# A change to a kernel

A Trainium2 kernel in Tile. Each change is traced through the code before it is run; then its result is given, and at the end why.

## The inputs

From the reference program:

~~~python
D_MODEL = 1024
BATCH = 1
SEQ = 512
DEPTH = 2
MIX_WIDTH = D_MODEL
SGU_CHUNK = 128
SGU_WIDTH = MIX_WIDTH // 2
SGU_GROUPS = 4
SGU_GROUP_DIM = SGU_WIDTH // SGU_GROUPS
ATT_WIDTH = MIX_WIDTH - SGU_WIDTH
ATT_HEAD_DIM = 64
ATT_HEADS = ATT_WIDTH // ATT_HEAD_DIM
IDX_HEADS = 4
IDX_HEAD_DIM = 64
TOPK_MAX = 256
ROPE_THETA = 500000.0
ROPE_FRACTION = 4
D_FF = 2816
Q_BLOCK = 128
RMS_EPS = 1e-6
N_MOD = 9
OFF_SGU_U = 0
OFF_SGU_V = OFF_SGU_U + SGU_WIDTH
OFF_Q = OFF_SGU_V + SGU_WIDTH
OFF_K = OFF_Q + ATT_WIDTH
OFF_V = OFF_K + ATT_WIDTH
OFF_IQ = OFF_V + ATT_WIDTH
OFF_IK = OFF_IQ + IDX_HEADS * IDX_HEAD_DIM
OFF_IW = OFF_IK + IDX_HEAD_DIM
PROJ_WIDTH = OFF_IW + IDX_HEADS
DEPTH_2 = 1
MEM_LEN = 256
HEAD_DIM = 64
LRU_WIDTH = D_MODEL // 2
LRU_BLOCKS = 8
LRU_BLOCK_W = LRU_WIDTH // LRU_BLOCKS
CONV_W = 4
LRU_C = 8.0
MOBA_HEADS = 4
MOBA_WIDTH = MOBA_HEADS * HEAD_DIM
MOBA_BLOCK = 256
MOBA_TOPK = 3
Q_CHUNK = 128
MEM_HEADS = 4
MEM_WIDTH = MEM_HEADS * HEAD_DIM
def setup_inputs(seed=0):
    out = dict(first_inputs(seed))
    for name, value in second_inputs(seed + 1).items():
        if name != "x":
            out[name + "_2"] = value
    return out
def setup_inputs(seed=0):
    import zlib
    import numpy as np
    out = dict(_drawn_inputs(seed))
    spreads = {}
    factors = {'ada_b': 2.798,
     'norm_ffn1': 8.0,
     'norm_mix': 5.538,
     'sgu_b': 8.0,
     'norm_ffn2': 8.0,
     'ffn1_norm_2': 6.474,
     'mix_norm_2': 4.797,
     'mem_norm_2': 8.0,
     'lru_conv_b_2': 10.167,
     'lru_a_b_2': 64.0,
     'lru_x_b_2': 45.988,
     'moba_q_norm_2': 27.766,
     'moba_k_norm_2': 24.904,
     'mem_q_norm_2': 8.0,
     'mem_k_norm_2': 8.0,
     'ffn2_norm_2': 21.596}
    for name, (base, spread) in spreads.items():
        noise = np.random.default_rng([zlib.crc32(name.encode()), seed]).standard_normal(out[name].shape)
        drawn = base * np.exp(spread * noise) if base else spread * noise
        out[name] = __import__('jax').numpy.asarray(drawn.astype(out[name].dtype))
    for name, factor in factors.items():
        out[name] = (out[name] * factor).astype(out[name].dtype)
    return out
~~~

## The kernel

This version passes the check below.

~~~python
from contextlib import ExitStack
import numpy as np
import concourse.bass as bass
import concourse.tile as tile
from concourse import mybir
from concourse._compat import with_exitstack
F32 = mybir.dt.float32
F32R = mybir.dt.float32r
I32 = mybir.dt.int32
AF = mybir.ActivationFunctionType
ALU = mybir.AluOpType
AX = mybir.AxisListType
L = 2
D = 1024
KD = D // 128
S = 512
NTB = S // 128
FF = 2816
KF = FF // 128
KH = KF // 2
HALF = S // 2
EPS = 1e-6
NEG = -3.0e38
GONE = -3.4e38
MAGIC = 12582912.0
PC = {}
_off = 0
for _n, _w in (
    ("ada_b", L * 72), ("norm_ffn1", L * 8), ("norm_mix", L * 8), ("norm_ffn2", L * 8),
    ("final_norm", 8), ("ffn1_norm_2", 8), ("mix_norm_2", 8), ("mem_norm_2", 8), ("ffn2_norm_2", 8),
    ("conv_w", 16), ("conv_b", 4), ("a_b", 4), ("x_b", 4), ("lam", 4),
    ("qn", 1), ("kn", 1), ("mqn", 1), ("mkn", 1), ("c", 8),
):
    PC[_n] = _off
    _off += _w
NPC = _off
CC = {}
_off = 0
for _n, _w in (("ident", 128), ("ones", 1), ("head", 2), ("invf", 1), ("sign", 1), ("halfpi", 1), ("zero", 1)):
    CC[_n] = _off
    _off += _w
NCC = _off
UNITS = ("iq", "k0", "k1", "q0", "q1", "v0", "v1", "va0", "va1", "u0", "u1")
UNITS2 = ("x0", "x1", "mk", "mq", "mv", "cq", "g0", "g1")
@with_exitstack
def body(ctx, tc, x_d, pos_d, pc_d, cst_d, cb_d, al_d, ada_d, f_in_d, f_out_d, iki_d, mix_d, sguw_d,
         sgub_d, mo_d, gate_d, mem_d, memw_d, mix2_d, out_d):
    nc = tc.nc
    PE, ACT, V, GP, SP = nc.tensor, nc.scalar, nc.vector, nc.gpsimd, nc.sync
    const = ctx.enter_context(tc.tile_pool(name="const", bufs=1))
    up = ctx.enter_context(tc.tile_pool(name="u", bufs=56))
    wp = ctx.enter_context(tc.tile_pool(name="w", bufs=2))
    sp = ctx.enter_context(tc.tile_pool(name="s", bufs=8))
    pp = ctx.enter_context(tc.tile_pool(name="ps", bufs=4, space=bass.MemoryType.PSUM))
    def U(dt=F32):
        return up.tile([128, 512], dt, tag="u", name="u")
    def PS():
        return pp.tile([128, 512], F32, tag="ps", name="ps")
    def PA():
        return pp.tile([128, 512], F32, tag="pa", name="pa")
    def pull(g, us):
        while us > 0:
            c = next(g, None)
            if c is None:
                return False
            us -= c
        return True
    def drain(g):
        pull(g, 1.0e9)
    def SM(n, tag="sm", bufs=4):
        return sp.tile([128, 16], F32, tag=tag, name="sm", bufs=bufs)[:, :n]
    def f(ap):
        return ap.bitcast(F32)
    cst = const.tile([128, NCC], F32, name="cst")
    pc = const.tile([128, NPC], F32, name="pc")
    ACT.dma_start(cst, cst_d)
    ACT.dma_start(pc, pc_d)
    def cc(name, w=1):
        return cst[:, CC[name]:CC[name] + w]
    def col(name, j=0, w=1):
        return pc[:, PC[name] + j:PC[name] + j + w]
    ident = cc("ident", 128)
    ones = cc("ones")
    xt = [up.tile([128, 512], F32, tag="u", name=f"x{k}") for k in range(KD)]
    for k in range(KD):
        SP.dma_start(xt[k], x_d[k])
    bg = []
    steps = []
    def run_bg(n):
        for _ in range(n):
            if bg:
                bg.pop(0)()
    half_done = []
    def run_step():
        if half_done:
            half_done.pop()()
        if steps:
            p = steps.pop(0)
            fn = ada_piece(*p) if isinstance(p, tuple) else p()
            if fn is not None:
                half_done.append(fn)
    last_load = [None]
    def load(src, dt=F32):
        t = U(dt)
        with tc.issue_after(last_load[0]):
            SP.dma_start(t, src)
        return t
    def wload(src, n, tag="", cap=2048):
        raw = wp.tile([128, 2048], F32, tag="raw", name="raw", bufs=3)
        last_load[0] = SP.dma_start(raw[:, :n], src).ins
        hi = wp.tile([128, cap], F32R, tag="hi" + tag, name="hi", bufs=2)
        ACT.copy(hi[:, :n], raw[:, :n])
        lo = wp.tile([128, cap], F32R, tag="lo" + tag, name="lo", bufs=2)
        V.tensor_tensor(lo[:, :n], raw[:, :n], f(hi[:, :n]), op=ALU.subtract)
        return hi[:, :n], lo[:, :n]
    def mm3(out, w, x, start, stop):
        PE.matmul(out, w[0], x[0], start=start, stop=False)
        PE.matmul(out, w[0], x[1], start=False, stop=False)
        PE.matmul(out, w[1], x[0], start=False, stop=stop)
    def split(src):
        hi = U(F32R)
        ACT.copy(hi, src)
        lo = U(F32R)
        V.tensor_tensor(lo, src, f(hi), op=ALU.subtract)
        return hi, lo
    def rsqrt(v, n, tag="nw"):
        y = SM(n, tag + "y")
        t = SM(n, tag + "t")
        a = SM(n, tag + "a")
        V.tensor_scalar(y.bitcast(I32), v.bitcast(I32), -0.5, 1597463007.0, op0=ALU.mult, op1=ALU.add)
        V.tensor_scalar(a, v, -0.5, None, op0=ALU.mult)
        cols = [slice(j, j + 1) for j in range(n)] if n <= 4 else [slice(0, n)]
        for _ in range(3):
            for j in cols:
                if n <= 4:
                    V.scalar_tensor_tensor(t[:, j], y[:, j], y[:, j], a[:, j], op0=ALU.mult, op1=ALU.mult)
                else:
                    V.tensor_tensor(t, y, y, op=ALU.mult)
                    V.tensor_tensor(t, t, a, op=ALU.mult)
            for j in cols:
                V.scalar_tensor_tensor(y[:, j], t[:, j], 1.5, y[:, j], op0=ALU.add, op1=ALU.mult)
        return y
    def bcast(out, c, n=128):
        PE.matmul(out, c.to_broadcast([128, n]), ident, start=True, stop=True)
    mods = {}
    cact = const.tile([128, 8], F32, name="cact")
    ACT.activation(cact, col("c", 0, 8), AF.Silu)
    def ada_piece(l, i):
        if i == 0:
            mods[l] = const.tile([128, 72], F32, name=f"mod{l}")
        first = l == 0 and i < 8
        if first:
            parts = [U() for _ in range(4)]
            for j in range(4):
                SP.dma_start(parts[j], ada_d[l, i, :, j * 512:(j + 1) * 512])
            ws = [parts[k // 2][:, (k % 2) * 256:(k % 2 + 1) * 256] for k in range(KD)]
        else:
            raw = wp.tile([128, 2048], F32, tag="raw", name="raw", bufs=3)
            SP.dma_start(raw, ada_d[l, i])
            ws = [raw[:, k * 256:(k + 1) * 256] for k in range(KD)]
        direct = 3 if first else 0
        acc = sp.tile([128, 256], F32, tag="acc", name="acc", bufs=2)
        for k in range(KD - direct):
            if k == 0:
                V.tensor_scalar(acc, ws[k], cact[:, 0:1], None, op0=ALU.mult)
            else:
                V.scalar_tensor_tensor(acc, ws[k], cact[:, k:k + 1], acc, op0=ALU.mult, op1=ALU.add)
        def columns():
            p = PA()
            for j in range(2):
                js = slice(j * 128, (j + 1) * 128)
                for k in range(KD - direct, KD):
                    PE.matmul(p[:, j:j + 1], ws[k][:, js], cact[:, k:k + 1], start=(k == KD - direct), stop=False)
                PE.matmul(p[:, j:j + 1], acc[:, js], ones, start=(direct == 0), stop=True)
            m = mods[l]
            if i < 8:
                dst = m[:, 0:16].rearrange("p (a b) -> p a b", a=2)[:, :, i]
                b = col("ada_b", l * 72, 16).rearrange("p (a b) -> p a b", a=2)[:, :, i]
            else:
                c0 = 16 + (i - 8) * 2
                dst = m[:, c0:c0 + 2]
                b = col("ada_b", l * 72 + c0, 2)
            V.tensor_tensor(dst, p[:, 0:2], b, op=ALU.add)
        return columns
    def comp(l, c):
        return mods[l][:, c * 8:(c + 1) * 8]
    h = [None] * KD
    class Norm:
        def __init__(self, gain, shift=None, gain2=None, xo=False):
            self.gain, self.shift, self.gain2 = gain, shift, gain2
            self.ss = U()
            self.ss2 = U() if gain2 is not None else None
            self.seen = set()
        def add(self, k, sl):
            first = sl.start not in self.seen
            self.seen.update(range(sl.start, sl.stop, HALF))
            for ss, g in ((self.ss, None), (self.ss2, self.gain2)):
                if ss is None:
                    continue
                kw = {} if g is None else {"scale": g[:, k:k + 1]}
                if first:
                    ACT.activation(ss[:, sl], xt[k][:, sl], AF.Square, **kw)
                else:
                    t = U()
                    ACT.activation(t[:, sl], xt[k][:, sl], AF.Square, **kw)
                    V.tensor_tensor(ss[:, sl], ss[:, sl], t[:, sl], op=ALU.add)
        def stats(self, sl):
            n = (sl.stop - sl.start) // 128
            p = PA()
            both = self.ss2 is not None
            for q, s_ in enumerate((self.ss, self.ss2) if both else (self.ss,)):
                for j in range(n):
                    t0 = sl.start + j * 128
                    PE.matmul(p[:, q * n + j:q * n + j + 1], s_[:, t0:t0 + 128], ones, start=True, stop=True)
            v = SM(2 * n, "nv")
            V.tensor_scalar(v[:, :n], p[:, :n], 1.0 / D, EPS, op0=ALU.mult, op1=ALU.add)
            y = rsqrt(v[:, :n], n)
            self.y1, self.y, self.n = None, y, n
            if both:
                v2 = v[:, n:2 * n]
                V.tensor_scalar(v2, p[:, n:2 * n], 1.0 / D, None, op0=ALU.mult)
                V.tensor_tensor(v2, v2, y, op=ALU.mult)
                V.tensor_tensor(v2, v2, y, op=ALU.mult)
                V.tensor_scalar(v2, v2, EPS, None, op0=ALU.add)
                y2 = rsqrt(v2, n, "nx")
                V.tensor_tensor(y2, y2, y, op=ALU.mult)
                self.y1, self.y = y, y2
        def spread(self):
            def one(y):
                R = PA()
                for j in range(self.n):
                    bcast(R[:, j * 128:(j + 1) * 128], y[:, j:j + 1])
                return R[:, :self.n * 128]
            self.R = one(self.y)
            self.R1 = None if self.y1 is None else one(self.y1)
        def apply(self, k, sl):
            y = U()[:, sl]
            V.scalar_tensor_tensor(y, xt[k][:, sl], self.gain[:, k:k + 1], self.R, op0=ALU.mult, op1=ALU.mult)
            hh, hl = h[k][0][:, sl], h[k][1][:, sl]
            if self.shift is None:
                ACT.copy(hh, y)
                V.tensor_tensor(hl, y, f(hh), op=ALU.subtract)
            else:
                b = self.shift[:, k:k + 1]
                ACT.activation(hh, y, AF.Identity, bias=b)
                V.scalar_tensor_tensor(hl, y, b, f(hh), op0=ALU.add, op1=ALU.subtract)
            if self.R1 is not None:
                V.scalar_tensor_tensor(xt[k][:, sl], xt[k][:, sl], self.gain2[:, k:k + 1], self.R1,
                                       op0=ALU.mult, op1=ALU.mult)
        def alloc(self):
            for k in range(KD):
                h[k] = (up.tile([128, 512], F32R, tag="u", name="hh"), up.tile([128, 512], F32R, tag="u", name="hl"))
    A, B, ALL = slice(0, HALF), slice(HALF, S), slice(0, S)
    def job(out, w, sl, ks=range(KD)):
        for k in ks:
            mm3(out[:, sl], w(k), (h[k][0][:, sl], h[k][1][:, sl]), k == 0, k == KD - 1)
            yield 0.65 * (sl.stop - sl.start) / S
    def fm(wt, m, width, base=0):
        hi, lo = wt
        return lambda k: (hi[:, k * width + base:k * width + base + m], lo[:, k * width + base:k * width + base + m])
    def outs(mo, w, sl, rhs, nk, upd, norm):
        p = PS()
        for k in range(nk):
            a, b = rhs(k)
            mm3(p[:, sl], w(k), (a[:, sl], b[:, sl]), k == 0, k == nk - 1)
            yield 0.65 * (sl.stop - sl.start) / S
        upd(mo, p, sl)
        if norm is not None:
            norm.add(mo, sl)
    def transition(tail, rhs, nk, upd, norm, mk_jobs):
        jobs = mk_jobs()
        for mo, w in tail:
            drain(outs(mo, w, A, rhs, nk, upd, norm))
        norm.alloc()
        def rest():
            for mo, w in tail:
                yield from outs(mo, w, B, rhs, nk, upd, norm)
        def start(sl):
            for k in range(KD):
                if k + 2 < KD:
                    norm.apply(k + 2, sl)
                for o, w in jobs:
                    mm3(o[:, sl], w(k), (h[k][0][:, sl], h[k][1][:, sl]), k == 0, k == KD - 1)
                    yield 0.325
        g = rest()
        pull(g, 2.2)
        norm.stats(A)
        pull(g, 3.2)
        norm.spread()
        norm.apply(0, A)
        norm.apply(1, A)
        drain(g)
        g = start(A)
        pull(g, 2.2)
        norm.stats(B)
        R = norm.R, norm.R1
        pull(g, 3.2)
        norm.spread()
        RB = norm.R, norm.R1
        norm.R, norm.R1 = R
        drain(g)
        norm.R, norm.R1 = RB
        norm.apply(0, B)
        norm.apply(1, B)
        drain(start(B))
        return jobs
    def ffn(idx, coef, norm_out, jobs, m0, next_jobs):
        act = {}
        def gate(m, pg, pu):
            t = U()
            ACT.activation(t, pg, AF.Silu)
            V.tensor_tensor(t, t, pu, op=ALU.mult)
            act[m] = split(t)
        for m in range(m0):
            gate(m, jobs[2 * m][0], jobs[2 * m + 1][0])
        def upd(mo, p, sl):
            cf = coef if isinstance(coef, float) else coef[:, mo:mo + 1]
            V.scalar_tensor_tensor(xt[mo][:, sl], p[:, sl], cf, xt[mo][:, sl], op0=ALU.mult, op1=ALU.add)
            if norm_out is None and last:
                SP.dma_start(out_d[mo], xt[mo])
        for half in range(2):
            last = half == 1
            for m in range(max(m0, half * KH), (half + 1) * KH):
                wt = wload(f_in_d[idx, m], 2048)
                pg, pu = PS(), PS()
                drain(job(pg, fm(wt, 128, 256, 0), ALL))
                drain(job(pu, fm(wt, 128, 256, 128), ALL))
                gate(m, pg, pu)
                run_step()
            def rhs(k, half=half):
                return act[half * KH + k]
            def weights(mo):
                return fm(wload(f_out_d[idx, half, mo], KH * 128, "o", KH * 128), 128, 128)
            split_tail = last and norm_out is not None
            for mo in range(KD - 2 if split_tail else KD):
                drain(outs(mo, weights(mo), ALL, rhs, KH, upd, norm_out if last else None))
                run_step()
            if split_tail:
                return transition([(mo, weights(mo)) for mo in (KD - 2, KD - 1)], rhs, KH, upd, norm_out, next_jobs)
        return None
    def ffn_jobs(idx, n=2):
        def make():
            jobs = []
            for m in range(n):
                wt = wload(f_in_d[idx, m], 2048)
                jobs += [(PS(), fm(wt, 128, 256, 0)), (PS(), fm(wt, 128, 256, 128))]
            return jobs
        return make
    def mix_units(li, part, half_cols):
        wt = wload(mo_d[li, part, half_cols], 1024, "o", KH * 128)
        return [fm(wt, 128, 256, j * 128) for j in range(2)]
    def mix_upd(coef):
        def upd(mo, p, sl):
            cf = coef if isinstance(coef, float) else coef[:, mo:mo + 1]
            V.scalar_tensor_tensor(xt[mo][:, sl], p[:, sl], cf, xt[mo][:, sl], op0=ALU.mult, op1=ALU.add)
        return upd
    def mix_out_a(li, ca, coef):
        upd = mix_upd(coef)
        for i in range(4):
            for j, w in enumerate(mix_units(li, 0, i)):
                yield from outs(2 * i + j, w, ALL, lambda k: ca[k], 4, upd, None)
    def mix_out_b(li, cat, coef, norm_out, next_jobs):
        upd = mix_upd(coef)
        for i in range(2):
            for j, w in enumerate(mix_units(li, 1, i)):
                drain(outs(2 * i + j, w, ALL, lambda k: cat[k], 4, upd, norm_out))
        tail = [(2 * i + j, w) for i in (2, 3) for j, w in enumerate(mix_units(li, 1, i))]
        return transition(tail, lambda k: cat[k], 4, upd, norm_out, next_jobs)
    def attention(blocks, cat, fill, per):
        items = [(qb, i, hd) for qb, heads in enumerate(blocks) for i, hd in enumerate(heads)]
        st = {}
        sums = {}
        o = {}
        late = []
        def score(n):
            qb, i, (qa, ka, width, bias, scale, va) = items[n]
            if i == 0:
                sums[qb] = SM(8, "sums")
            s_ = PA()
            PE.matmul(s_[:, :width], qa, ka, start=True, stop=True)
            p = U()
            mx = SM(1, "mx")
            if bias is not None:
                V.tensor_tensor_reduce(out=p[:, :width], in0=s_[:, :width], in1=bias, scale=1.0, scalar=GONE,
                                       op0=ALU.add, op1=ALU.max, accum_out=mx)
                src = p
            else:
                V.tensor_reduce(out=mx, in_=s_[:, :width], axis=AX.X, op=ALU.max)
                src = s_
            nm = SM(1, "nm")
            V.tensor_scalar(nm, mx, -scale, None, op0=ALU.mult)
            ACT.activation(p[:, :width], src[:, :width], AF.Exp, bias=nm, scale=scale,
                           accum_out=sums[qb][:, i:i + 1])
            st[n] = p
        def turn(n):
            width = items[n][2][2]
            p = st[n]
            t = PA()
            for b in range(width // 128):
                PE.transpose(t[:, b * 128:(b + 1) * 128], p[:, b * 128:(b + 1) * 128], ident)
            pt = U()
            if n % 2:
                ACT.copy(pt[:, :width], t[:, :width])
            else:
                V.tensor_copy(pt[:, :width], t[:, :width])
            st[n] = pt
        def gather(n):
            qb, i, (qa, ka, width, bias, scale, va) = items[n]
            if i == 0:
                o[qb] = PS()
            pt = st.pop(n)
            nk = width // 128
            for b in range(nk):
                PE.matmul(o[qb][:, i * 64:(i + 1) * 64], pt[:, b * 128:(b + 1) * 128], va(b),
                          start=(b == 0), stop=(b == nk - 1))
            if i == 7:
                rs = SM(8, "rs")
                V.reciprocal(rs, sums[qb])
                on = U()
                V.tensor_tensor(on.rearrange("p (h d) -> p h d", h=8), o[qb].rearrange("p (h d) -> p h d", h=8),
                                rs.unsqueeze(2).to_broadcast([128, 8, 64]), op=ALU.mult)
                late.append((n + 2, qb, on))
        def close(qb, on):
            t = PS()
            qs = slice(qb * 128, (qb + 1) * 128)
            for j in range(4):
                PE.transpose(t[:, j * 128:(j + 1) * 128], on[:, j * 128:(j + 1) * 128], ident)
            for j in range(4):
                tj = t[:, j * 128:(j + 1) * 128]
                ACT.copy(cat[j][0][:, qs], tj)
                V.tensor_tensor(cat[j][1][:, qs], tj, f(cat[j][0][:, qs]), op=ALU.subtract)
        N = len(items)
        for n in range(N + 6):
            if n < N:
                score(n)
            pull(fill, per)
            if 2 <= n < N + 2:
                turn(n - 2)
            if 4 <= n < N + 4:
                gather(n - 4)
            while late and late[0][0] <= n - 4:
                _, qb, on = late.pop(0)
                close(qb, on)
        for _, qb, on in late:
            close(qb, on)
        drain(fill)
    cb = const.tile([128, 512], F32, name="cb")
    cos_t = const.tile([128, 512], F32, name="cos")
    sin_t = const.tile([128, 512], F32, name="sin")
    def rope_tables():
        GP.dma_start(cb, cb_d)
        pi = up.tile([128, 512], I32, tag="u", name="pi")
        GP.dma_start(pi, pos_d.to_broadcast([128, 512]))
        ang = U()
        V.tensor_copy(ang, pi)
        V.tensor_scalar(ang, ang, cc("invf"), None, op0=ALU.mult)
        n = U()
        V.tensor_scalar(n, ang, float(1.0 / (2.0 * np.pi)), MAGIC, op0=ALU.mult, op1=ALU.add)
        V.tensor_scalar(n, n, -MAGIC, None, op0=ALU.add)
        rest = 2.0 * np.pi
        for bits in (5, 13, 20, None):
            c = float(np.float32(rest)) if bits is None else float(np.floor(rest * 2.0 ** bits) / 2.0 ** bits)
            rest -= c
            V.scalar_tensor_tensor(ang, n, -c, ang, op0=ALU.mult, op1=ALU.add)
        lim = float(np.nextafter(np.float32(np.pi), np.float32(0)))
        V.tensor_scalar(ang, ang, lim, -lim, op0=ALU.min, op1=ALU.max)
        ACT.activation(sin_t, ang, AF.Sin)
        V.tensor_scalar(sin_t, sin_t, cc("sign"), None, op0=ALU.mult)
        a = U()
        ACT.activation(a, ang, AF.Abs)
        ACT.activation(cos_t, a, AF.Sin, bias=cc("halfpi"), scale=-1.0)
    SHUF = [*range(8, 16), *range(0, 8), *range(16, 32)]
    def rope(p, m=128):
        xf = U()
        ACT.copy(xf[:m], p[:m])
        sh = U()
        V.stream_shuffle(sh[:m], xf[:m], SHUF)
        V.tensor_tensor(sh[:m], sh[:m], sin_t[:m], op=ALU.mult)
        V.tensor_tensor(xf[:m], xf[:m], cos_t[:m], op=ALU.mult)
        V.tensor_tensor(xf[:m], xf[:m], sh[:m], op=ALU.add)
        return xf
    def tok_major(wts, width):
        ps = [PS() for _ in range(NTB)]
        nu = len(wts)
        per = KD // nu
        for i, get in enumerate(wts):
            hi, lo = get()
            for tb in range(NTB):
                for kk in range(per):
                    k = i * per + kk
                    ts_ = slice(tb * 128, (tb + 1) * 128)
                    hw, lw = hi[:, kk * width:(kk + 1) * width], lo[:, kk * width:(kk + 1) * width]
                    hh, hl = h[k][0][:, ts_], h[k][1][:, ts_]
                    o = ps[tb][:, :width]
                    PE.matmul(o, hh, hw, start=(k == 0), stop=False)
                    PE.matmul(o, hh, lw, start=False, stop=False)
                    PE.matmul(o, hl, hw, start=False, stop=(k == KD - 1))
                run_bg(1)
        return ps
    def fm_pair(src):
        wt = wload(src, 2048)
        r = []
        for j in range(2):
            p = PS()
            drain(job(p, fm(wt, 128, 256, j * 128), ALL))
            yield p
            run_bg(3)
    def unit(l, name):
        return mix_d[l, UNITS.index(name)]
    def mix_jobs(l):
        def make():
            wk = wload(iki_d[l], KD * 68)
            wq = wload(unit(l, "iq"), 2048)
            return [(PS()[:68], fm(wk, 68, 68)), (PS(), fm(wq, 128, 256)), (PS(), fm(wq, 128, 256, 128))]
        return make
    def token_mix(l, jobs, norm_out, coef, next_jobs):
        pk = jobs[0][0]
        raw = U()
        ACT.copy(raw[:68], pk)
        pw = PA()
        for tb in range(NTB):
            PE.matmul(pw[:, tb * 4:tb * 4 + 4], raw[:68, tb * 128:(tb + 1) * 128], ident[:68, 64:68],
                      start=True, stop=True)
        wi = SM(16, "wi")
        V.tensor_copy(wi, pw[:, :16])
        ki = rope(raw, 64)
        GP.dma_start(ki[64:128], ki[0:64])
        iq = [rope(jobs[1 + j][0]) for j in range(2)]
        score = [None] * NTB
        def idx_block(qb):
            width = (qb + 1) * 128
            sc = up.tile([128, 512], F32, tag="u", name="score")
            score[qb] = sc
            for hd in range(4):
                r = (hd % 2) * 64
                p = PA()
                PE.matmul(p[:, :width], iq[hd // 2][r:r + 64, qb * 128:(qb + 1) * 128], ki[r:r + 64, :width],
                          start=True, stop=True)
                t = U()
                ACT.activation(t[:, :width], p[:, :width], AF.Relu)
                prev = cb[:, 384 - qb * 128:512] if hd == 0 else sc[:, :width]
                V.scalar_tensor_tensor(sc[:, :width], t[:, :width], wi[:, qb * 4 + hd:qb * 4 + hd + 1], prev,
                                       op0=ALU.mult, op1=ALU.add)
        def topk(qb):
            width = (qb + 1) * 128
            sc = score[qb]
            m8 = SM(8, "m8")
            V.max(out=m8, in_=sc[:, :width])
            V.match_replace(out=sc[:, :width], in_to_replace=m8, in_values=sc[:, :width], imm_value=GONE)
        def bias(qb):
            width = (qb + 1) * 128
            sc = score[qb]
            V.tensor_scalar(sc[:, :width], sc[:, :width], 0.5 * (NEG + GONE), -1.0e30, op0=ALU.is_gt, op1=ALU.mult)
        kt, qt = [], []
        for i, n in enumerate(("k0", "k1", "q0", "q1")):
            for p in fm_pair(unit(l, n)):
                (kt if i < 2 else qt).append(rope(p))
            if i < 3:
                idx_block(i + 1)
                bg.extend([lambda qb=i + 1: topk(qb)] * 16)
                bg.append(lambda qb=i + 1: bias(qb))
        vt = []
        for p in tok_major([lambda n=n: wload(unit(l, n), 2048) for n in ("v0", "v1")], 512):
            t = U()
            ACT.copy(t, p)
            vt.append(t)
        va = []
        for p in tok_major([lambda n=n: wload(unit(l, n), 2048) for n in ("va0", "va1")], 512):
            t = U()
            ACT.activation(t, p, AF.Gelu)
            va.append(t)
        sw = load(sguw_d[l])
        GP.affine_select(out=sw, in_=sw, pattern=[[0, 4], [1, 128]], compare_op=ALU.is_ge, fill=0.0, base=0,
                         channel_multiplier=-1)
        sb = load(sgub_d[l].to_broadcast([128, 512]))
        gu = []
        for n in ("u0", "u1"):
            for p in fm_pair(unit(l, n)):
                t = U()
                ACT.activation(t, p, AF.Gelu)
                gu.append(t)
        ca = []
        for g in range(4):
            p = PS()
            for n in range(NTB):
                PE.matmul(p[:, n * 128:(n + 1) * 128], va[n][:, g * 128:(g + 1) * 128],
                          sw[:, g * 128:(g + 1) * 128], start=True, stop=True)
            t = U()
            V.tensor_tensor(t.rearrange("p (n t) -> p n t", n=4), p.rearrange("p (n t) -> p n t", n=4),
                            sb[:, g * 128:(g + 1) * 128].unsqueeze(1).to_broadcast([128, 4, 128]), op=ALU.add)
            V.tensor_tensor(t, t, gu[g], op=ALU.mult)
            ca.append(split(t))
        run_bg(len(bg))
        cat = [(U(F32R), U(F32R)) for _ in range(4)]
        blocks = []
        for qb in range(NTB):
            width = (qb + 1) * 128
            heads = []
            for hd in range(8):
                r = (hd % 2) * 64
                b = cb[:, 384:512] if qb == 0 else score[qb][:, :width]
                heads.append((qt[hd // 2][r:r + 64, qb * 128:(qb + 1) * 128], kt[hd // 2][r:r + 64, :width], width, b,
                              0.125, lambda kb, hd=hd: vt[kb][:, hd * 64:(hd + 1) * 64]))
            blocks.append(heads)
        attention(blocks, cat, mix_out_a(l, ca, coef), 0.6)
        return mix_out_b(l, cat, coef, norm_out, next_jobs)
    def head_norm(p, n_tok, gain, out):
        nt = n_tok // 128
        raw = U()
        ACT.copy(raw[:, :n_tok], p)
        sq = U()
        ACT.activation(sq[:, :n_tok], p, AF.Square)
        yield
        s_ = PA()
        for tb in range(nt):
            PE.matmul(s_[:, tb * 2:tb * 2 + 2], sq[:, tb * 128:(tb + 1) * 128], cc("head", 2), start=True, stop=True)
        v = SM(2 * nt, "hv")
        V.tensor_scalar(v, s_[:, :2 * nt], 1.0 / 64, EPS, op0=ALU.mult, op1=ALU.add)
        y = rsqrt(v, 2 * nt, "hn")
        V.tensor_copy(sq[:, :n_tok].rearrange("p (j d) -> p j d", d=64),
                      y.unsqueeze(2).to_broadcast([128, 2 * nt, 64]))
        yield
        R = PA()
        for tb in range(nt):
            PE.matmul(R[:, tb * 128:(tb + 1) * 128], sq[:, tb * 128:(tb + 1) * 128], ident, start=True, stop=True)
        V.scalar_tensor_tensor(out, raw[:, :n_tok], gain, R[:, :n_tok], op0=ALU.mult, op1=ALU.mult)
    mem_t = {}
    def mem_steps():
        NM = 256
        mt, mh, w = [], [], {}
        m = {}
        def chunk(k):
            return mt[k // 2][:, (k % 2) * NM:(k % 2 + 1) * NM]
        def fetch():
            mt.extend(load(mem_d[j]) for j in range(4))
            ss = U()[:, :NM]
            for k in range(KD):
                if k == 0:
                    ACT.activation(ss, chunk(k), AF.Square)
                else:
                    t = U()[:, :NM]
                    ACT.activation(t, chunk(k), AF.Square)
                    V.tensor_tensor(ss, ss, t, op=ALU.add)
            m["ss"] = ss
        def stats():
            p = PA()
            for j in range(2):
                PE.matmul(p[:, j:j + 1], m["ss"][:, j * 128:(j + 1) * 128], ones, start=True, stop=True)
            v = SM(2, "nv")
            V.tensor_scalar(v, p[:, :2], 1.0 / D, EPS, op0=ALU.mult, op1=ALU.add)
            m["y"] = rsqrt(v, 2, "mw")
        def apply():
            R = PA()
            for j in range(2):
                bcast(R[:, j * 128:(j + 1) * 128], m["y"][:, j:j + 1])
            mh.extend((U(F32R), U(F32R)) for _ in range(4))
            for k in range(KD):
                sl = slice((k % 2) * NM, (k % 2 + 1) * NM)
                t = U()[:, :NM]
                V.scalar_tensor_tensor(t, chunk(k), col("mem_norm_2", k), R[:, :NM], op0=ALU.mult, op1=ALU.mult)
                ACT.copy(mh[k // 2][0][:, sl], t)
                V.tensor_tensor(mh[k // 2][1][:, sl], t, f(mh[k // 2][0][:, sl]), op=ALU.subtract)
        def x(k):
            o = (k % 2) * NM
            return mh[k // 2][0][:, o:o + NM], mh[k // 2][1][:, o:o + NM]
        mem_t["k"], mem_t["v"] = mk, mv = U(), U()
        stage = [None, None]
        def keys(j):
            def go():
                if j == 0:
                    m["w"] = wload(memw_d[0], 2048)
                def products():
                    p = PA()
                    wj = fm(m["w"], 128, 256, j * 128)
                    for k in range(KD):
                        mm3(p[:, :NM], wj(k), x(k), k == 0, k == KD - 1)
                    stage[j] = head_norm(p[:, :NM], NM, col("mkn"), mk[:, j * NM:(j + 1) * NM])
                    next(stage[j])
                return products
            return go
        def keys_norm(i):
            def go():
                for g in stage:
                    next(g, None)
            return go
        def values(tb):
            def go():
                if tb == 0:
                    m["w"] = wload(memw_d[1], 2048)
                def products():
                    p = PA()
                    wv = m["w"]
                    for k in range(KD):
                        xh, xl = x(k)
                        ts_ = slice(tb * 128, (tb + 1) * 128)
                        ww = (wv[0][:, k * 256:(k + 1) * 256], wv[1][:, k * 256:(k + 1) * 256])
                        PE.matmul(p[:, :256], xh[:, ts_], ww[0], start=(k == 0), stop=False)
                        PE.matmul(p[:, :256], xh[:, ts_], ww[1], start=False, stop=False)
                        PE.matmul(p[:, :256], xl[:, ts_], ww[0], start=False, stop=(k == KD - 1))
                    ACT.copy(mv[:, tb * 256:(tb + 1) * 256], p[:, :256])
                return products
            return go
        return [fetch, stats, apply, keys(0), keys(1), values(0), keys_norm(0), values(1), keys_norm(1)]
    def unit2(name):
        return mix2_d[UNITS2.index(name)]
    def mix2_jobs():
        w0 = wload(unit2("x0"), 2048)
        return [(PS(), fm(w0, 128, 256)), (PS(), fm(w0, 128, 256, 128))]
    def mix_2(jobs, norm_out, next_jobs):
        gw = [load(gate_d[i]) for i in range(2)]
        sm = SM(4, "lsp")
        z = SM(4, "lz")
        e = SM(4, "le")
        s2 = SM(4, "ls")
        V.tensor_scalar(z, col("lam", 0, 4), -1.0, None, op0=ALU.mult)
        ACT.activation(e, z, AF.Abs)
        ACT.activation(e, e, AF.Exp, scale=-1.0)
        V.tensor_scalar(sm, e, 2.0, None, op0=ALU.add)
        V.reciprocal(sm, sm)
        V.tensor_tensor(e, e, sm, op=ALU.mult)
        V.tensor_tensor(s2, e, e, op=ALU.mult)
        V.tensor_scalar(sm, s2, 1.0 / 17, 1.0 / 15, op0=ALU.mult, op1=ALU.add)
        for d in (13, 11, 9, 7, 5, 3, 1):
            V.tensor_tensor(sm, sm, s2, op=ALU.mult)
            V.tensor_scalar(sm, sm, 1.0 / d, None, op0=ALU.add)
        V.tensor_tensor(sm, sm, e, op=ALU.mult)
        V.tensor_scalar(sm, sm, 2.0, None, op0=ALU.mult)
        V.tensor_scalar(z, z, 0.0, None, op0=ALU.max)
        V.tensor_tensor(sm, sm, z, op=ALU.add)
        V.tensor_scalar(sm, sm, -4.0, None, op0=ALU.mult)
        qg = SM(2, "qg")
        V.tensor_scalar(qg[:, 0:1], col("qn"), 0.125, None, op0=ALU.mult)
        V.tensor_scalar(qg[:, 1:2], col("mqn"), 0.125, None, op0=ALU.mult)
        lru = [None] * 4
        xb = [None] * 4
        gr = [None] * 4
        def conv(c, p):
            x = U()
            ACT.copy(x, p)
            y = U()
            cw = [col("conv_w", c * 4 + j) for j in range(4)]
            V.tensor_scalar(y, x, cw[3], col("conv_b", c), op0=ALU.mult, op1=ALU.add)
            for j in range(3):
                d = 3 - j
                V.scalar_tensor_tensor(y[:, d:], x[:, :S - d], cw[j], y[:, d:], op0=ALU.mult, op1=ALU.add)
            xb[c] = y
        def gates(c):
            y = xb[c]
            pr, pi = PA(), PA()
            PE.matmul(pr, gw[0][:, c * 128:(c + 1) * 128], y, start=True, stop=True)
            PE.matmul(pi, gw[1][:, c * 128:(c + 1) * 128], y, start=True, stop=True)
            r = U()
            ACT.activation(r, pr, AF.Sigmoid, bias=col("a_b", c))
            g = U()
            ACT.activation(g, pi, AF.Sigmoid, bias=col("x_b", c))
            V.tensor_tensor(y, y, g, op=ALU.mult)
            ACT.activation(r, r, AF.Tanh, scale=sm[:, c:c + 1])
            gr[c] = r, g
        def scan(c):
            y, (r, g) = xb[c], gr[c]
            rec = U()
            V.tensor_scalar(rec, r, -1.0, 1.0, op0=ALU.mult, op1=ALU.add)
            V.reciprocal(rec, rec)
            V.scalar_tensor_tensor(g, r, 1.0, rec, op0=ALU.add, op1=ALU.mult)
            ACT.activation(r, r, AF.Sqrt, scale=-4.0)
            V.tensor_tensor(r, r, rec, op=ALU.mult)
            V.memset(r[:, 0:1], 1.0)
            V.tensor_tensor(y, y, r, op=ALU.mult)
            V.tensor_tensor_scan(rec, g, y, 0.0, ALU.mult, ALU.add)
            lru[c] = rec
        for c in range(2):
            conv(c, jobs[c][0])
        for j, p in enumerate(fm_pair(unit2("x1"))):
            conv(2 + j, p)
            gates(j)
        mk = [up.tile([128, 512], F32, tag="u", name="mk2") for _ in range(2)]
        mq = [up.tile([128, 512], F32, tag="u", name="mq2") for _ in range(2)]
        cq = [up.tile([128, 512], F32, tag="u", name="cq2") for _ in range(2)]
        mv = []
        live = []
        def beat(new=None):
            for g in list(live):
                if next(g, 0) == 0:
                    live.remove(g)
            if new is not None:
                next(new)
                live.append(new)
        for j, p in enumerate(fm_pair(unit2("mk"))):
            beat(head_norm(p, S, col("kn"), mk[j]))
            gates(2 + j)
        for j, p in enumerate(fm_pair(unit2("mq"))):
            beat(head_norm(p, S, qg[:, 0:1], mq[j]))
            scan(j)
        for j, p in enumerate(fm_pair(unit2("cq"))):
            beat(head_norm(p, S, qg[:, 1:2], cq[j]))
            scan(2 + j)
        beat()
        for p in tok_major([lambda: wload(unit2("mv"), 2048)], 256):
            t = U()
            ACT.copy(t[:, :256], p[:, :256])
            mv.append(t)
        while live:
            beat()
        ca = []
        c = 0
        for n in ("g0", "g1"):
            for p in fm_pair(unit2(n)):
                t = U()
                ACT.activation(t, p, AF.Gelu_apprx_tanh)
                V.tensor_tensor(t, t, lru[c], op=ALU.mult)
                ca.append(split(t))
                c += 1
        al = [load(al_d[i]) for i in range(4)]
        cat = [(U(F32R), U(F32R)) for _ in range(4)]
        blocks = []
        for qb in range(NTB):
            width = (qb + 1) * 128
            qs = slice(qb * 128, (qb + 1) * 128)
            heads = []
            for hd in range(4):
                r = (hd % 2) * 64
                heads.append((mq[hd // 2][r:r + 64, qs], mk[hd // 2][r:r + 64, :width], width,
                              al[hd][:, 384 - qb * 128:512], 1.0, lambda kb, hd=hd: mv[kb][:, hd * 64:(hd + 1) * 64]))
            for hd in range(4):
                r = (hd % 2) * 64
                heads.append((cq[hd // 2][r:r + 64, qs], mem_t["k"][r:r + 64, (hd // 2) * 256:(hd // 2 + 1) * 256], 256,
                              None, 1.0,
                              lambda kb, hd=hd: mem_t["v"][:, kb * 256 + hd * 64:kb * 256 + (hd + 1) * 64]))
            blocks.append(heads)
        attention(blocks, cat, mix_out_a(2, ca, 1.0), 0.6)
        return mix_out_b(2, cat, 1.0, norm_out, next_jobs)
    def gains(l, which, c):
        g = const.tile([128, 8], F32, name=f"g{l}{which}")
        V.scalar_tensor_tensor(g, comp(l, c), 1.0, col(which, l * 8, 8), op0=ALU.add, op1=ALU.mult)
        return g
    def halved(l, c):
        g = const.tile([128, 8], F32, name=f"hc{l}{c}")
        V.tensor_scalar(g, comp(l, c), 0.5, None, op0=ALU.mult)
        return g
    def first_phase():
        gs = const.tile([128, 8], F32, name="gs0")
        n = Norm(gs, None)
        for k in range(KD):
            n.add(k, ALL)
        n.stats(ALL)
        n.spread()
        xr = []
        for k in range(KD):
            xr.append(U())
            V.tensor_tensor(xr[k], xt[k], n.R, op=ALU.mult)
        n.alloc()
        NP = 3
        jobs = []
        pieces = [ada_piece(0, 0)]
        for k in range(KD):
            if k + 1 < KD:
                pieces.append(ada_piece(0, k + 1))
            pieces[k]()
            if k < 2:
                wt = wload(f_in_d[0, k], 2048)
                jobs += [(PS(), fm(wt, 128, 256, 0)), (PS(), fm(wt, 128, 256, 128))]
            elif k == 2:
                raw = wp.tile([128, 2048], F32, tag="raw", name="raw", bufs=3)
                SP.dma_start(raw, f_in_d[0, k])
                wt = [split(raw[:, j * 512:(j + 1) * 512]) for j in range(4)]
                for b in range(2):
                    jobs.append((PA(), lambda kk, b=b: tuple(
                        t[:, (kk % 2) * 256 + b * 128:(kk % 2) * 256 + (b + 1) * 128] for t in wt[kk // 2])))
            V.scalar_tensor_tensor(gs[:, k:k + 1], comp(0, 1)[:, k:k + 1], 1.0, col("norm_ffn1", k),
                                   op0=ALU.add, op1=ALU.mult)
            t = U()
            V.tensor_scalar(t, xr[k], gs[:, k:k + 1], comp(0, 0)[:, k:k + 1], op0=ALU.mult, op1=ALU.add)
            ACT.copy(h[k][0], t)
            V.tensor_tensor(h[k][1], t, f(h[k][0]), op=ALU.subtract)
            for i, (o, w) in enumerate(jobs):
                for kk in ([k] if k > i // 2 else range(k + 1)):
                    mm3(o, w(kk), h[kk], kk == 0, kk == KD - 1)
        return jobs
    steps.extend([(0, i) for i in range(8, 36)] + [(1, i) for i in range(36)])
    def need(l, c):
        last = (l, 7 if c < 2 else 11 + (c - 2) * 4)
        while steps and isinstance(steps[0], tuple) and steps[0] <= last:
            run_step()
        if half_done:
            half_done.pop()()
    class LateNorm(Norm):
        def __init__(self, mk, **kw):
            Norm.__init__(self, None, **kw)
            self.mk = mk
        def stats(self, sl):
            if self.gain is None:
                self.gain, self.shift = self.mk()
            Norm.stats(self, sl)
    class Coef:
        def __init__(self, l, c, half):
            self.l, self.c, self.half, self.v = l, c, half, None
        def __getitem__(self, ix):
            if self.v is None:
                need(self.l, self.c)
                self.v = halved(self.l, self.c) if self.half else comp(self.l, self.c)
            return self.v[ix]
    def mod_norm(l, which, c):
        def mk():
            need(l, c + 1)
            return gains(l, which, c + 1), comp(l, c)
        return LateNorm(mk)
    jobs = first_phase()
    rope_tables()
    for l in range(L):
        n_mix = mod_norm(l, "norm_mix", 3)
        jobs = ffn(2 * l, Coef(l, 2, True), n_mix, jobs, 3 if l == 0 else 2, mix_jobs(l))
        n_f2 = mod_norm(l, "norm_ffn2", 6)
        jobs = token_mix(l, jobs, n_f2, Coef(l, 5, False), ffn_jobs(2 * l + 1))
        if l == 0:
            norm = mod_norm(1, "norm_ffn1", 0)
        else:
            g = const.tile([128, 8], F32, name="gfin")
            V.tensor_tensor(g, col("final_norm", 0, 8), col("ffn1_norm_2", 0, 8), op=ALU.mult)
            norm = Norm(g, None, gain2=col("final_norm", 0, 8))
        jobs = ffn(2 * l + 1, Coef(l, 8, True), norm, jobs, 2, ffn_jobs(2 * l + 2))
    n_mix = Norm(col("mix_norm_2", 0, 8))
    steps.extend(mem_steps())
    jobs = ffn(4, 0.5, n_mix, jobs, 2, mix2_jobs)
    n_f2 = Norm(col("ffn2_norm_2", 0, 8))
    jobs = mix_2(jobs, n_f2, ffn_jobs(5))
    ffn(5, 0.5, None, jobs, 2, None)
def _cols(a, n):
    return np.ascontiguousarray(a).reshape(-1, n, 128).transpose(2, 0, 1).reshape(128, -1)
def _fm(w):
    return w.reshape(KD, 128, -1).transpose(1, 0, 2).reshape(128, -1)
def _constants():
    f4 = np.float32
    cst = np.zeros((128, NCC), f4)
    p = np.arange(128)
    cst[:, CC["ident"]:CC["ident"] + 128] = np.eye(128)
    cst[:, CC["ones"]] = 1.0
    cst[:64, CC["head"]] = 1.0
    cst[64:, CC["head"] + 1] = 1.0
    inv = f4(500000.0) ** (-np.arange(0, 16, 2, dtype=f4) / f4(16))
    d = p % 64
    rot = d < 16
    cst[rot, CC["invf"]] = inv[d[rot] % 8]
    cst[:, CC["sign"]] = np.where(d < 8, -1.0, 1.0)
    cst[:, CC["halfpi"]] = np.pi / 2
    dist = p[:, None] - np.arange(S)[None, :] + (S - 128)
    cb = np.where(dist >= 0, 0.0, NEG).astype(f4)
    al = np.stack([np.where(dist >= 0, -(2.0 ** (-2.0 * (i + 1))) * dist, -1.0e30) for i in range(4)]).astype(f4)
    return cst, cb, al
def kernel(**inputs):
    import concourse.bacc as _bacc
    from concourse.bass_utils import run_bass_kernel_spmd as _run
    v = {k: np.asarray(a) for k, a in inputs.items()}
    cst, cb, al = _constants()
    pc = [None] * 0
    for name, a, n in (
        ("ada_b", v["ada_b"], 72), ("norm_ffn1", v["norm_ffn1"], 8), ("norm_mix", v["norm_mix"], 8),
        ("norm_ffn2", v["norm_ffn2"], 8), ("final_norm", v["final_norm"], 8), ("ffn1_norm_2", v["ffn1_norm_2"], 8),
        ("mix_norm_2", v["mix_norm_2"], 8), ("mem_norm_2", v["mem_norm_2"], 8), ("ffn2_norm_2", v["ffn2_norm_2"], 8),
        ("conv_w", v["lru_conv_w_2"].reshape(4, 4, 128).transpose(1, 0, 2), 16), ("conv_b", v["lru_conv_b_2"], 4),
        ("a_b", v["lru_a_b_2"], 4), ("x_b", v["lru_x_b_2"], 4), ("lam", v["lru_lambda_2"], 4),
        ("qn", np.tile(v["moba_q_norm_2"], 2), 1), ("kn", np.tile(v["moba_k_norm_2"], 2), 1),
        ("mqn", np.tile(v["mem_q_norm_2"], 2), 1), ("mkn", np.tile(v["mem_k_norm_2"], 2), 1), ("c", v["c"], 8),
    ):
        pc.append(_cols(a, n))
    pc = np.concatenate(pc, axis=1)
    def ada(w):
        w = w.reshape(KD, 128, 9, 4, 2, 128)
        a = w[:, :, 0:2].reshape(KD, 128, 2, 8, 128).transpose(3, 1, 0, 2, 4).reshape(8, 128, 2048)
        b = w[:, :, 2:].transpose(2, 3, 1, 0, 4, 5).reshape(28, 128, 2048)
        return np.concatenate([a, b])
    def f_in(w):
        return w.reshape(KD, 128, 2, KF, 128).transpose(3, 1, 0, 2, 4).reshape(KF, 128, 2048)
    def f_out(w):
        return w.reshape(2, KH, 128, KD, 128).transpose(0, 3, 2, 1, 4).reshape(2, KD, 128, KH * 128)
    def pair(w, c0):
        return _fm(w[:, c0:c0 + 256])
    def tokm(w, c0, j):
        return w[j * 512:(j + 1) * 512, c0:c0 + 512].reshape(4, 128, 512).transpose(1, 0, 2).reshape(128, 2048)
    def units(w):
        return np.stack([
            pair(w, 2560), pair(w, 1536), pair(w, 1792), pair(w, 1024), pair(w, 1280),
            tokm(w, 2048, 0), tokm(w, 2048, 1), tokm(w, 512, 0), tokm(w, 512, 1), pair(w, 0), pair(w, 256)])
    w1, w2 = v["mix_w_in"], v["w_in_2"][0]
    gates = np.zeros((2, 2, 64, 4, 2, 64), np.float32)
    for i, n in enumerate(("lru_a_w_2", "lru_x_w_2")):
        for e in range(2):
            gates[i, e, :, :, e] = v[n][0].reshape(4, 2, 64, 64)[:, e].transpose(1, 0, 2)
    gates = gates.reshape(2, 128, 512)
    f_ws = [(v["ffn1_w_in"][0], v["ffn1_w_out"][0]), (v["ffn2_w_in"][0], v["ffn2_w_out"][0]),
            (v["ffn1_w_in"][1], v["ffn1_w_out"][1]), (v["ffn2_w_in"][1], v["ffn2_w_out"][1]),
            (v["ffn1_w_in_2"][0], v["ffn1_w_out_2"][0]), (v["ffn2_w_in_2"][0], v["ffn2_w_out_2"][0])]
    mow = [v["mix_w_out"][0], v["mix_w_out"][1], v["w_out_2"][0]]
    arrays = {
        "x": v["x"][0].T.reshape(KD, 128, S),
        "positions": v["positions"],
        "pc": pc,
        "cst": cst,
        "cb": cb,
        "al": al,
        "ada": np.stack([ada(w) for w in v["ada_w"]]),
        "f_in": np.stack([f_in(a) for a, _ in f_ws]),
        "f_out": np.stack([f_out(b) for _, b in f_ws]),
        "iki": np.stack([_fm(w[:, 2816:2884]) for w in w1]),
        "mix": np.stack([units(w) for w in w1]),
        "sguw": v["sgu_w"].transpose(0, 3, 1, 2).reshape(L, 128, 512),
        "sgub": v["sgu_b"].reshape(L, 1, 512),
        "mo": np.stack([w.reshape(2, 4, 128, 4, 256).transpose(0, 3, 2, 1, 4).reshape(2, 4, 128, 1024) for w in mow]),
        "gate": gates,
        "mem": v["mem_2"][0].T.reshape(4, 2, 128, 256).transpose(0, 2, 1, 3).reshape(4, 128, 512),
        "memw": np.stack([_fm(v["mem_w_kv_2"][0][:, i * 256:(i + 1) * 256]) for i in range(2)]),
        "mix2": np.stack([_fm(w2[:, c0:c0 + 256]) for c0 in (0, 256, 1280, 1024, 1536, 1792, 512, 768)]),
    }
    nc = _bacc.Bacc("TRN2", target_bir_lowering=False, num_devices=1)
    feed, args = {}, []
    for name, a in arrays.items():
        a = np.ascontiguousarray(a)
        feed[f"in_{name}_dram"] = a
        args.append(nc.dram_tensor(f"in_{name}_dram", a.shape, mybir.dt.from_np(a.dtype), kind="ExternalInput").ap())
    args.append(nc.dram_tensor("out_0_dram", (KD, 128, S), F32, kind="ExternalOutput").ap())
    with tile.TileContext(nc) as tc:
        body(tc, *args)
    r = _run(nc, [feed], core_ids=[0])
    got = r.results[0]["out_0_dram"]
    return np.ascontiguousarray(got.reshape(D, S).T).reshape(1, S, D)
~~~

## The check

Each version is built for the chip and then run in the instruction-level simulator with its race detector on. The run must end, and the outputs must be finite and agree with the reference within bounds. A version can fail by a data race, a semaphore race, a deadlock, NaN or inf, wrong values, a read of memory that it has not written, or a refusal by the build. The simulator fills memory that was never written with NaN and refuses most reads of bytes that still belong to an earlier tile. Tile gives a tile its slot at its first write; tiles of one tag take their slots in the order in which the code first writes them, while other ready work may be reordered; a deadlock over slots is found when the kernel is built.

## Change 1, to the kernel above

~~~diff
--- before.py
+++ after.py
@@ -48,7 +48,7 @@
     nc = tc.nc
     PE, ACT, V, GP, SP = nc.tensor, nc.scalar, nc.vector, nc.gpsimd, nc.sync
     const = ctx.enter_context(tc.tile_pool(name="const", bufs=1))
-    up = ctx.enter_context(tc.tile_pool(name="u", bufs=56))
+    up = ctx.enter_context(tc.tile_pool(name="u", bufs=47))
     wp = ctx.enter_context(tc.tile_pool(name="w", bufs=2))
     sp = ctx.enter_context(tc.tile_pool(name="s", bufs=8))
     pp = ctx.enter_context(tc.tile_pool(name="ps", bufs=4, space=bass.MemoryType.PSUM))
@@ -150,7 +150,7 @@
             mods[l] = const.tile([128, 72], F32, name=f"mod{l}")
         first = l == 0 and i < 8
         if first:
-            parts = [U() for _ in range(4)]
+            parts = [wp.tile([128,512],F32,tag="ad",name="ad",bufs=8) for _ in range(4)]
             for j in range(4):
                 SP.dma_start(parts[j], ada_d[l, i, :, j * 512:(j + 1) * 512])
             ws = [parts[k // 2][:, (k % 2) * 256:(k % 2 + 1) * 256] for k in range(KD)]
~~~

### Trace

1. Hunk 1 lowers pool `u` from 56 to 47 slots of [128,512] fp32 (2 KiB per partition each). This covers every `U()` and every `tag="u"` tile. Hunk 2 moves the four `parts` tiles of `ada_piece(0, 0..7)` from tag `u` to new tag `ad` in pool `w`, with 8 slots of 2 KiB. Shapes, indices and DMA sources stay the same.

2. Space: `u` gives back 9 × 2 = 18 KiB and `ad` takes 16 KiB, so the total falls by 2 KiB. No refusal for space.

3. Tag `ad`: does an eight-slot ring hold? Each piece takes four slots. `pieces` runs one ahead: piece k+1 is created, then `pieces[k]()` reads `ws[5..7]` of piece k. Pieces k and k+1 fill 8 slots. Piece k+2 is written after `pieces[k]()` in the code, and piece k's readers need nothing from k+2. The slots come free. The DMA target and the vector and matmul operands are still fp32 SBUF tiles, and each is written in full before it is read.

4. First phase on 47 slots: x 8, xr 8, at most 16 h tiles, 8 split tiles at `k == 2`, and one temporary make 41 even without counting xr releases. It fits.

5. FFN without memory work: x 8 + h 16 = 24. `act` grows by two per gate. At `gate(10)` there are 20 old tiles plus `t`, hi and lo, giving 24 + 23 = 47. It fits exactly.

6. `token_mix` near its high point: x 8, h 16, kt and qt 4, scores 3, vt 4, va 4, sw and sb 2, gu 4 = 45. The next tiles come after u1, the last reader of h. It fits. In `mix_2` before g0: x 8, h 16, lru 4, mk/mq/cq 6, mv 4, memory K and V 2 = 40. The gated pairs then add two and release one lru each. It fits through the last read of h.

7. FFN 4 also runs `mem_steps`. Are ada steps still ahead of them? There are 28 + 36 = 64. FFN 0 makes 8+8+11+6 = 33 calls and FFN 1 makes 9+8+11+6 = 34, so the queue is empty by then. In FFN 4 half 0, m = 2 runs fetch, 3 stats, 4 apply, 5 `keys(0)`, and 6 the `keys(0)` products.

8. Slots by hand. After `gate(2)`: 24 + 6 = 30. Fetch adds mt 4, ss and a temporary: 36. After `gate(4)`: 24 + 10 + 4 mt = 38. `apply` writes eight `mh` tiles while mt drains, peaking at 44 at most, and ends at 24 + 10 + 8 = 42. `gate(5)` ends at 44. `gate(6)` peaks at exactly 47 with `t`, hi and lo, and ends at 46.

9. At m = 6 `run_step` pops the `keys(0)` products, which call `head_norm` up to its first yield: `ACT.copy(raw[:, :n_tok], p)` takes slot 47, and `ACT.activation(sq[:, :n_tok], p, AF.Square)` needs a 48th.

10. Can reordered later work free one? x is updated and read to the end. The h tiles are read by the gate and up products of m = 11..21, and those in turn need PSUM turnover through gates that write new `u` tiles. The 14 act tiles are read by half 0's outputs, whose accumulation needs act 7..10, all first written after `sq`. The `mh` tiles are read by `keys(1)` and `values(0)`, whose own first writes (`raw` of j=1, `mv`) come later in tag `u`. `raw` is last read in the final stage of `head_norm`, which needs `sq`. Every one of the 47 holders waits on a tile queued behind `sq`.

11. Does that method wrongly condemn 56 slots? A plain count there reaches 57 at hi of `gate(9)`: 24 + 18 acts + `mh` 8 + raw/sq 4 + `mv` 1 = 55, `t` 56, hi 57. At that point the `values(1)` products need only pool `w` and PSUM and write the already placed `mv`. `pg` and `pu` of m = 9 are released once `t` is made. Those products can move ahead and free all eight `mh` tiles. The 56-slot case has an escape; the 47-slot case at `sq` has none.

12. The `ad` tag gives relief only in the first phase; it gives FFN 4 nothing back for the nine slots removed. Later attention pressure is met after this point.

13. Ranking: the only fault found is the slot cycle at `sq` in FFN 4. It depends on first-write order and lifetimes, so it holds on every schedule. It should appear as a deadlock when the kernel is built, ahead of any data result.

Verdict before the run: it deadlocks (chance of passing: 4 in 100).

### Result

The version deadlocked.

~~~text
DeadlockException: Deadlock detected!
Tile u_15941 (needed by I-15942, InstActivation from kernel.py::612) is waiting for a slot of tag 'u' (without tag= or offset=, a tile's tag is its name) of pool 'u' (bufs=47); all of that tag's slots are held by hh_15006, hh_15008, hh_15010, hh_15012, hh_15014, hh_15016, hh_15018, hh_15020, hl_15007, hl_15009, hl_15011, hl_15013, hl_15015, hl_15017, hl_15019, hl_15021, u_15486, u_15488, u_15493, u_15495, u_15556, u_15558, u_15650, u_15652, u_15735, u_15737, u_15742, u_15743, u_15744, u_15745, u_15746, u_15747, u_15748, u_15749, u_15841, u_15843, u_15910, u_15912, u_15939, x0_74, x1_75, x2_76, [cut]
Tile hi_16265 (needed by I-16266, InstTensorCopy from kernel.py::112) is waiting for a slot of tag 'hi' (without tag= or offset=, a tile's tag is its name) of pool 'w' (bufs=2); all of that tag's slots are held by hi_16037, hi_16202.
Tile ps_16206 (needed by I-16208, InstMatmult from kernel.py::117) is waiting for a slot of tag 'ps' (without tag= or offset=, a tile's tag is its name) of pool 'ps' (bufs=4); all of that tag's slots are held by ps_15949, ps_15950, ps_16047, ps_16048.
Tile hi_16444 (needed by I-16445, InstTensorCopy from kernel.py::112) is waiting for a slot of tag 'hio' of pool 'w' (bufs=2); all of that tag's slots are held by hi_16362, hi_16403.
Tile raw_16524 (needed by I-16525, InstDMACopy from kernel.py::110) is waiting for a slot of tag 'raw' (without tag= or offset=, a tile's tag is its name) of pool 'w' (bufs=3); all of that tag's slots are held by raw_16263, raw_16442, raw_16483.
If the tiles on a line above must be live at the same time, raise bufs= for their tag or give some of them another tag.
  line 1020, in kernel: with tile.TileContext(nc) as tc:
~~~

## Trying a fix

Steps 9 and 10 found this: `u_15941` is `sq` of `keys(0)`. Its 47 holders are 16 `hh`/`hl`, 14 act tiles, eight `mh` (`u_15742` to `u_15749`), `raw` `u_15939` and, with the list cut after `x2_76`, likely all eight x tiles. The `hi`, `ps`, `hio` and `raw` lines follow behind it.

~~~diff
--- before.py
+++ after.py
@@ -654,5 +654,6 @@
             for j in range(2):
                 bcast(R[:, j * 128:(j + 1) * 128], m["y"][:, j:j + 1])
-            mh.extend((U(F32R), U(F32R)) for _ in range(4))
+            mh.extend(tuple(wp.tile([128, 512], F32R, tag="ad", name="mh", bufs=8) for _ in range(2))
+                      for _ in range(4))
             for k in range(KD):
                 sl = slice((k % 2) * NM, (k % 2 + 1) * NM)
@@ -701,5 +702,5 @@
                 return products
             return go
-        return [fetch, stats, apply, keys(0), keys(1), values(0), keys_norm(0), values(1), keys_norm(1)]
+        return [fetch, stats, apply, keys(0), keys(1), keys_norm(0), keys_norm(1), values(0), values(1)]
     def unit2(name):
         return mix2_d[UNITS2.index(name)]
@@ -920,5 +921,5 @@
         jobs = ffn(2 * l + 1, Coef(l, 8, True), norm, jobs, 2, ffn_jobs(2 * l + 2))
     n_mix = Norm(col("mix_norm_2", 0, 8))
-    steps.extend(mem_steps())
+    steps.extend([lambda: None] * 17 + mem_steps())
     jobs = ffn(4, 0.5, n_mix, jobs, 2, mix2_jobs)
     n_f2 = Norm(col("ffn2_norm_2", 0, 8))
~~~

The eight `mh` tiles fill the idle `ad` ring. Seventeen empty steps move the memory work to half 1, and the new order ends the keys before the values. Then `gate(20)` needs 24 + 18 + 2 + 3 = 47, and `gate(21)` can take slots of h, whose last products precede it. No space is added. The risks are the exact fits at `gate(10)`, `gate(20)` and, by hand count, 47 in the attention of `mix_2`. Chance of passing: 88 in 100.

The patched version passed the check.

The build accepts the slot order and the simulated run gives correct values; no chip ran the patched version. The patch cures the fault with `bufs=47` and both hunks kept. It gives up the overlap of memory work with half 0 of FFN 4, and its 17 must follow if the `run_step` calls in `ffn` change. None of the three edits was tested alone, and the exact fits rest on hand counts.

## Why change 1 failed

The rule, stated under "The check", is that tiles of one tag are first written in code order, so a full tag can be relieved only by a holder whose remaining accesses need nothing queued behind the waiting tile. Before the change, nine more slots let both key pairs and `mv` be placed, after which the value products could free the `mh` tiles, as step 11 argues.

On a chip. The build stops while the instructions are being ordered, so no program exists and nothing reaches a chip.

The trace in hindsight. The forecast was right. Steps 8 to 10 decided it, and the message bears them out: a full tag of 47 and a waiting activation write of `sq`.

Step 6 is false: "kt and qt 4" is 8, since `fm_pair` yields two tiles for each of four units, so its sum "= 45" is 49. The u0/u1 products need only PSUM for their output, so h can leave early; the failing build had already got past that point, and the patched version passes there with the same 47 slots.

Step 10 names `keys(1)` and `values(0)` as the readers of `mh` but omits `values(1)`, the last of them. The products of `keys(1)` and `values(0)` also do not wait for the first writes of `raw` and `mv`, since they write only PSUM tiles of tag `pa`. By the code's order, the `pa` tile of `values(1)` is first written after the `s_` tiles of `keys_norm(0)`, whose first product reads `sq`, so the products of `values(1)` do wait behind `sq` and the step's conclusion stands.

Step 12 holds for the change as written, but the idle `ad` ring could give FFN 4 eight slots back, and the patched version uses it so. The passing run also settles that the second hunk's eight slots are safe in the first phase, in the simulator.

To carry over. When a shared tag's `bufs` is cut, count its live tiles at each first write, above all where background steps interleave with a main loop, and at each overflow ask whether any holder's last access can run without a tile queued behind it, in the PSUM tags too.
